# A change to a kernel

A Trainium2 kernel in Tile. Each change is traced through the code before it is run; then its result is given, and at the end why.

## The inputs

From the reference program:

~~~python
D_MODEL = 1024
BATCH = 1
SEQ = 256
DEPTH = 2
CTX_LEN = 256
GRID_W = 64
CONV_DIM = 512
CONV_K = 31
NA_HEADS = 8
HEAD_DIM = 64
NA_DIM = NA_HEADS * HEAD_DIM
NA_KH_MAX = 8
NA_KW = 16
ROPE_THETA = 10000.0
FFN_DIM = 2816
FFN_CONV_K = 3
N_BRANCH = 2
EPS = 1e-6
GLU_END = 2 * CONV_DIM
QKV_END = GLU_END + 3 * NA_DIM
IN_DIM = QKV_END + N_BRANCH * D_MODEL
N_MIXERS = 2
SB_HEADS = 16
SB_HEAD_DIM = D_MODEL // SB_HEADS
Q_BLOCK = 128
D_RNN = (D_MODEL * 5) // 4
LRU_BLOCKS = 10
LRU_BLOCK_W = D_RNN // LRU_BLOCKS
CONV_W = 4
LRU_C = 8.0
D_FF = ((8 * D_MODEL // 3 + 127) // 128) * 128
N_SUB = 3
MACARON_W = 0.5
N_SB_LAYERS = (DEPTH + 1) // 2
N_LRU_LAYERS = DEPTH // 2
_drawn_inputs = setup_inputs
def setup_inputs(seed=0):
    out = dict(first_inputs(seed))
    for name, value in second_inputs(seed + 1).items():
        if name != "x":
            out[name + "_2"] = value
    return out
def setup_inputs(seed=0):
    import zlib
    import numpy as np
    out = dict(_drawn_inputs(seed))
    spreads = {}
    factors = {'norm1_g': 8.0,
     'conv_dw_b': 6.096,
     'conv_ln_g': 8.0,
     'conv_ln_b': 8.0,
     'na_rpb': 8.0,
     'norm2_g': 5.443,
     'ffn_dw_b': 4.849,
     'lru_b_r_2': 7.524,
     'lru_b_i_2': 3.331,
     'final_norm_g_2': 2.803}
    for name, (base, spread) in spreads.items():
        noise = np.random.default_rng([zlib.crc32(name.encode()), seed]).standard_normal(out[name].shape)
        drawn = base * np.exp(spread * noise) if base else spread * noise
        out[name] = jnp.asarray(drawn.astype(out[name].dtype))
    for name, factor in factors.items():
        out[name] = (out[name] * factor).astype(out[name].dtype)
    return out
~~~

## The kernel

This version passes the check below. Parts that the changes do not touch are left out, as marked.

~~~python
import math
from contextlib import ExitStack
import numpy as np
import concourse.bass as bass
import concourse.tile as tile
from concourse import mybir
from concourse._compat import with_exitstack
F32 = mybir.dt.float32
F32R = mybir.dt.float32r
AF = mybir.ActivationFunctionType
ALU = mybir.AluOpType
AX = mybir.AxisListType
P = 128
D = 1024
T = 256
KD = 8
FFN = 2816
KF = 22
CK = 31
CPAD = 15
UW = T + 2 * CPAD
RNN = 1280
KR = 10
EPS = 1e-6
NEG = -1.0e30
N_HALVES = 562
FILL_NS = 15000
C_ID, C_ONE, C_R, C_U, C_TRI, C_COS, C_SIN = 0, 128, 256, 384, 512, 640, 896
NC_COLS = 1152
_VEC = [
# ... lines 31 to 38 left out
VO = {}
# ... lines 40 to 43 left out
NV_COLS = _o
class Weights:
    AHEAD_LOAD = 3
    AHEAD_SPLIT = 2
    def __init__(self, nc, pool_raw, pool_hl, dram):
        self.nc, self.pr, self.ph, self.dram = nc, pool_raw, pool_hl, dram
        self.pos = 0
        self.order = []
        self.raw = {}
        self.hl = {}
        self.n_load = 0
        self.n_split = 0
    def load_to(self, i):
        while self.n_load <= min(i, N_HALVES - 1):
            t = self.pr.tile([P, 1024], F32, tag="raw", name="raw")
            self.nc.sync.dma_start(out=t, in_=self.dram[self.n_load])
            self.raw[self.n_load] = t
            self.n_load += 1
    def split_to(self, i):
        while self.n_split <= min(i, N_HALVES - 1):
            self.load_to(self.n_split)
            r = self.raw.pop(self.n_split)
            h = self.ph.tile([P, 1024], F32R, tag="whi", name="whi")
            l = self.ph.tile([P, 1024], F32R, tag="wlo", name="wlo")
            self.nc.scalar.copy(h, r)
            self.nc.vector.tensor_tensor(l, r, h.bitcast(F32), op=ALU.subtract)
            self.hl[self.n_split] = (h, l)
            self.n_split += 1
            self.load_to(self.n_split + self.AHEAD_LOAD - 1)
    def block(self, key, r0, c0, n=1):
        half, o = divmod(self.pos, 8)
        assert o + n <= 8
        self.split_to(half + self.AHEAD_SPLIT)
        if o == 0:
            self.hl.pop(half - 1, None)
        h, l = self.hl[half]
        self.order.append((key, r0, c0, n))
        self.pos += n
        s = slice(o * P, (o + n) * P)
        return h[:, s], l[:, s]
@with_exitstack
def two_block_kernel(ctx: ExitStack, tc: tile.TileContext, order, xT_d, ctxT_d, wst, mv, vec_d, cst_d, rpb_d, wri_d, out_d):
    nc = tc.nc
    V, S, PE, G = nc.vector, nc.scalar, nc.tensor, nc.gpsimd
    one = ctx.enter_context(tc.tile_pool(name="one", bufs=1))
    praw = ctx.enter_context(tc.tile_pool(name="praw", bufs=4))
    phl = ctx.enter_context(tc.tile_pool(name="phl", bufs=3))
    pada = ctx.enter_context(tc.tile_pool(name="pada", bufs=4))
    ptmp = ctx.enter_context(tc.tile_pool(name="ptmp", bufs=8))
    pbig = ctx.enter_context(tc.tile_pool(name="pbig", bufs=2))
    psml = ctx.enter_context(tc.tile_pool(name="psml", bufs=6))
    pslot = ctx.enter_context(tc.tile_pool(name="pslot", bufs=1))
    pps = ctx.enter_context(tc.tile_pool(name="pps", bufs=6, space=bass.MemoryType.PSUM))
    cst = one.tile([P, NC_COLS], F32, name="cst")
    vec = one.tile([P, NV_COLS], F32, name="vec")
    xT = one.tile([P, KD, 2 * T], F32, name="xT")
    h_hi = one.tile([P, KD, 2 * T], F32R, name="h_hi")
    h_lo = one.tile([P, KD, 2 * T], F32R, name="h_lo")
    ssq = one.tile([P, 2 * T], F32, name="ssq")
    rstd = one.tile([P, 2 * T], F32, name="rstd")
    csil = one.tile([P, 24], F32, name="csil")
    crep = one.tile([P, 2, KD, 2, 16], F32, name="crep")
    mod = one.tile([P, 30 + 12, KD], F32, name="mod")
    eps_c = one.tile([P, 1], F32, name="eps_c")
    am = one.tile([P, 16, KD], F32, name="am")
    ident, ones = cst[:, C_ID:C_ID + P], cst[:, C_ONE:C_ONE + P]
    rmat, umat = cst[:, C_R:C_R + P], cst[:, C_U:C_U + P]
    cos_t, sin_t = cst[:, C_COS:C_COS + T], cst[:, C_SIN:C_SIN + T]
    def vcol(name, i, n=1):
        return vec[:, VO[name] + i:VO[name] + i + n]
    class Slots:
        def __init__(self, first, w, dt=F32):
            self.first, self.w, self.dt, self.t = first, w, dt, {}
        def __getitem__(self, i):
            per = 512 // self.w
            s = i // per
            if self.first + s >= 24:
                if not self.t:
                    self.t[0] = wide()
                return self.t[0][:, i * self.w:i * self.w + self.w]
            if s not in self.t:
                n = f"s{self.first + s}"
                self.t[s] = pslot.tile([P, 512], self.dt, tag=n, name=n)
            o = i % per * self.w
            return self.t[s][:, o:o + self.w]
    def wide():
        return pslot.tile([P, 2288], F32, tag="wide", name="wide")
    def tmp(w=512, dt=F32):
        return ptmp.tile([P, 512], dt, tag="tmp", name="tmp")[:, :w]
    def psum():
        return pps.tile([P, 512], F32, tag="ps", name="ps")
    W = Weights(nc, praw, phl, wst)
    order.append(W)
    mvq = []
    bg = []
    def pump(ns):
        while ns > 0 and bg:
            try:
                ns -= next(bg[0])
            except StopIteration:
                bg.pop(0)
    def finish(g):
        for _ in g:
            pass
        for lst in (bg, mvq):
            if g in lst:
                lst.remove(g)
    ada_loaded = {}
    ada_next = [2 * KD]
    def ada_first():
        for g in range(2):
            for k in range(KD):
                for h in range(2):
                    n = (g * KD + k) * 2 + h
                    if n < 24:
                        t = pslot.tile([P, 512], F32, tag=f"s{n}", name=f"s{n}")
                    elif n < 28:
                        if n == 24:
                            wd = wide()
                        t = wd[:, 512 * (n - 24):512 * (n - 23)]
                    else:
                        t = tmp()
                    nc.sync.dma_start(out=t, in_=mv[g, k, :, 512 * h:512 * h + 512])
                    ada_loaded[g * KD + k, h] = t
    def ada_load(n):
        while ada_next[0] < min(n, 30 * KD):
            g, k = divmod(ada_next[0], KD)
            t = pada.tile([P, 1024], F32, tag="ada", name="ada")
            nc.sync.dma_start(out=t, in_=mv[g, k])
            for h in range(2):
                ada_loaded[ada_next[0], h] = t[:, 512 * h:512 * h + 512]
            ada_next[0] += 1
    def matvec(g, cset, jobs):
        q = pps.tile([P, 512], F32, tag="mv", name="mv", bufs=1)
        for k in range(0, KD, 2):
            n = g * KD + k
            if g > 1:
                ada_load(n + 4)
            for e in range(2):
                for h in range(2):
                    r = 64 * h + 32 * e
                    PE.matmul(
                        q[r:r + 32, :], lhsT=crep[:, cset, k + e].rearrange("p a b -> p (a b)"),
                        rhs=ada_loaded.pop((n + e, h)), start=k == 0, stop=k == KD - 2,
                    )
            if g > 1:
                ada_load(n + 6)
            yield 900
        while fin:
            finalize()
        rows = pada.tile([P, 512], F32, tag="rows", name="rows", bufs=1)
        S.copy(rows, q)
        fin.append((g, rows, jobs))
    def finalize():
        g, rows, jobs = fin.pop(0)
        q = psum()
        for j in range(4):
            PE.transpose(q[:, j * P:j * P + P], rows[:, j * P:j * P + P], ident)
        qv = q.rearrange("p (j h e x) -> p h e j x", j=4, h=2, e=2)
        for v, slot, bcol in jobs:
            m = mod[:, slot, :].rearrange("p (h j) -> p h j", h=2)
            b = vec[:, bcol:bcol + KD].rearrange("p (h j) -> p h j", h=2)
            V.tensor_tensor(m, qv[:, :, 0, :, 16 * v], b, op=ALU.add)
            V.tensor_tensor(m, qv[:, :, 1, :, 16 * v], m, op=ALU.add)
    fin = []
    mv_tasks = {}
    for l in range(2):
        for j in range(6):
            jobs = [(0, l * 6 + j, VO["b_ada"] + 48 * l + 8 * j)]
            if l == 0 or j < 2:
                jobs.append((1, 30 + (j if l == 0 else 6 + j), VO["b_ada"] + 48 * l + 8 * j))
            mv_tasks[l * 6 + j] = matvec(l * 6 + j, 0, jobs)
    for l in range(2):
        for j in range(9):
            s = 12 + 9 * l + j
            mv_tasks[s] = matvec(s, 1, [(0, s, VO["mod_b"] + 72 * l + 8 * j)])
    def fill(steps):
        while steps > 0 and mvq:
            try:
                if next(mvq[0]):
                    steps -= 1
            except StopIteration:
                mvq.pop(0)
    hooks = []
    since = [0]
    def tick(pe_ns):
        if fin:
            finalize()
        if hooks:
            try:
                next(hooks[0])
            except StopIteration:
                hooks.pop(0)
        since[0] += pe_ns
        if since[0] > FILL_NS:
            since[0] -= FILL_NS
            fill(1)
    def drain_hooks():
        while hooks:
            tick(0)
    def need(*slots):
        for s in slots:
            finish(mv_tasks[s])
            while any(f[0] <= s for f in fin):
                finalize()
    def ss_add(k, t0, t1):
        x = xT[:, k, t0:t1]
        if k == 0:
            S.activation(ssq[:, t0:t1], x, AF.Square)
        else:
            q = tmp(t1 - t0)
            S.activation(q, x, AF.Square)
            V.tensor_tensor(ssq[:, t0:t1], ssq[:, t0:t1], q, op=ALU.add)
    def rsqrt(y, q, n, width):
        S.activation(y, q, AF.Abs_reciprocal_sqrt, scale=1.0 / width, bias=eps_c)
        v, t = tmp(n), tmp(n)
        V.tensor_scalar(v, q, -0.5 / width, -0.5 * EPS, op0=ALU.mult, op1=ALU.add)
        V.tensor_tensor(t, y, y, op=ALU.mult)
        V.tensor_tensor(t, t, v, op=ALU.mult)
        V.scalar_tensor_tensor(y, t, 1.5, y, op0=ALU.add, op1=ALU.mult)
    def rstd_of(t0, t1, steps=3):
        n = t1 - t0
        q = psum()
        PE.matmul(q[:, :n], lhsT=ones, rhs=ssq[:, t0:t1], start=True, stop=True)
        fill(steps)
        rsqrt(rstd[:, t0:t1], q[:, :n], n, D)
    lazy = []
    def norm_split(segs):
        def one_tile(k):
            for t0, t1, a, sh in segs:
                hp = tmp(t1 - t0)
                V.scalar_tensor_tensor(
                    hp, xT[:, k, t0:t1], a[:, k:k + 1], rstd[:, t0:t1], op0=ALU.mult, op1=ALU.mult
                )
                s = sh[:, k:k + 1]
                S.activation(h_hi[:, k, t0:t1], hp, AF.Identity, bias=s)
                V.scalar_tensor_tensor(
                    h_lo[:, k, t0:t1], hp, s, h_hi[:, k, t0:t1].bitcast(F32), op0=ALU.add, op1=ALU.subtract
                )
        assert not lazy
        lazy.extend((one_tile, k) for k in range(KD))
    def scaled(slot, sc, g):
        a = am[:, slot]
        V.scalar_tensor_tensor(a, sc, 1.0, g, op0=ALU.add, op1=ALU.mult)
        return a
    def mm3(q, wb, rh, rl, start, stop):
        wh, wl = wb
        PE.matmul(q, lhsT=wh, rhs=rh, start=start, stop=False)
        PE.matmul(q, lhsT=wh, rhs=rl, start=False, stop=False)
        PE.matmul(q, lhsT=wl, rhs=rh, start=False, stop=stop)
    def proj(key, cols, ks, rhs, n, evac, pump_ns, r0=0, group=1):
        i = 0
        while i < len(cols):
            part = cols[i:i + group]
            i += len(part)
            ns = len(part) * len(ks) * 3 * n * 0.425
            qs = [psum() for _ in part]
            for j, k in enumerate(ks):
                for _ in range(2 if j == 0 else 1):
                    if lazy:
                        f, kk = lazy.pop(0)
                        f(kk)
                for q, c in zip(qs, part):
                    rh, rl = rhs(k)
                    mm3(q[:, :n], W.block(key, r0 + k * P, c), rh, rl, j == 0, j == len(ks) - 1)
                if group > 1:
                    pump(pump_ns * group / len(ks))
            if group == 1:
                pump(pump_ns)
            for c, q in zip(part, qs):
                evac(c, q)
            tick(ns)
            group = 1
    def hrhs(t0, t1):
        return lambda k: (h_hi[:, k, t0:t1], h_lo[:, k, t0:t1])
    def split_out(hi, lo, src):
        S.copy(hi, src)
        V.tensor_tensor(lo, src, hi.bitcast(F32), op=ALU.subtract)
    def seg_view(ap, ns):
        return ap.rearrange("p (s t) -> p s t", s=ns)
    def mixer1(l, first_group):
# ... lines 325 to 327 left out
        key = ("w_in", l)
        upad = wide()[:, :4 * ns * UW].rearrange("p (i s t) -> p i s t", s=ns, t=UW)
        cacc = Slots(0, n_tok)
        qT, kT, vt = Slots(4, 512), Slots(8, 512), Slots(12, 512)
# ... lines 332 to 337 left out
        def glu_evac(c, q):
            if c < 512:
                pend[c] = q
                return
            sg = tmp(n_tok)
            S.activation(sg, q[:, :n_tok], AF.Sigmoid)
            i = (c - 512) // P
            V.tensor_tensor(
                upad[:, i, :, CPAD:CPAD + T], seg_view(pend.pop(c - 512)[:, :n_tok], ns), seg_view(sg, ns), op=ALU.mult
            )
        def conv_task():
            for i in range(4):
                acc = seg_view(cacc[i], ns)
                for t in range(CK):
                    w = vcol("conv_dw", (l * CK + t) * 4 + i)
                    src = upad[:, i, :, t:t + T]
                    if t == 0:
                        S.activation(acc, src, AF.Identity, scale=w, bias=vcol("conv_dw_b", l * 4 + i))
                    else:
                        V.scalar_tensor_tensor(acc, src, w, acc, op0=ALU.mult, op1=ALU.add)
                        yield n_tok * 1.04 + 130
        cols = [c for i in range(4) for c in (P * i, 512 + P * i)]
        proj(key, cols, range(KD), hrhs(0, n_tok), n_tok, glu_evac, 0, group=4 if first_group else 1)
        conv = conv_task()
        bg.insert(0, conv)
        def rope(dst):
            yield
            rp = psum()
            PE.matmul(rp[:, :T], lhsT=rmat, rhs=dst, start=True, stop=True)
            t1 = tmp(T)
            V.tensor_tensor(t1, rp[:, :T], sin_t, op=ALU.mult)
            t2 = tmp(T)
            V.tensor_tensor(t2, dst, cos_t, op=ALU.mult)
            V.tensor_tensor(dst, t1, t2, op=ALU.add)
        def q_evac(c, q):
            i = (c - 1024) // P
            S.activation(qT[i][:, :n_tok], q[:, :n_tok], AF.Copy, scale=0.125)
            hooks.append(rope(qT[i][:, :T]))
        def k_evac(c, q):
            i = (c - 1536) // P
            S.copy(kT[i], q)
            hooks.append(rope(kT[i][:, :T]))
        proj(key, [1024 + P * i for i in range(4)], range(KD), hrhs(0, n_tok), n_tok, q_evac, pz)
        proj(key, [1536 + P * i for i in range(4)], range(KD), hrhs(0, 2 * T), 2 * T, k_evac, pz)
        def v_half(half):
            qs = [psum() for _ in range(4)]
            for k in range(KD):
                wh, wl = W.block(key, k * P, 2048 + 256 * half, 2)
                for c in range(4):
                    tk = slice(P * c, P * c + P)
                    PE.matmul(qs[c][:, :T], lhsT=h_hi[:, k, tk], rhs=wh, start=k == 0, stop=False)
                    PE.matmul(qs[c][:, :T], lhsT=h_lo[:, k, tk], rhs=wh, start=False, stop=False)
                    PE.matmul(qs[c][:, :T], lhsT=h_hi[:, k, tk], rhs=wl, start=False, stop=k == KD - 1)
                pump(pz * 0.5)
                if k % 2:
                    tick(2600)
            for c in range(4):
                S.copy(vt[c][:, 256 * half:256 * half + 256], qs[c][:, :T])
        units = [(0, i, qc) for i in range(4) for qc in range(2)]
# ... lines 397 to 399 left out
        halves = [slice(0, 64), slice(64, P)]
        def stage_a(u):
            kind, i, qc = u
            tq = T * kind + P * qc
            qs = [psum() for _ in range(2)]
            for kc in ((0, 1) if kind == 0 else (1,)):
                o = kc * T if kind == 0 else 0
                for q, hp in zip(qs, halves):
                    PE.matmul(
                        q[:, o:o + T], lhsT=qT[i][hp, tq:tq + P], rhs=kT[i][hp, kc * T:kc * T + T], start=True, stop=True
                    )
            ss = []
            for e, q in enumerate(qs):
                if kind == 0:
                    b = psml.tile([P, T], F32, tag="rpb", name="rpb", bufs=2)
                    nc.sync.dma_start(out=b, in_=rpb_d[l, 2 * i + e, qc])
                    s = tmp()
                    S.copy(s[:, T:], q[:, T:])
                    V.tensor_tensor(s[:, :T], q[:, :T], b, op=ALU.add)
                else:
                    s = q[:, :T]
                ss.append(s)
            mxs = []
            for s in ss:
                mx = psml.tile([P, 1], F32, tag="mx", name="mx")
                V.tensor_reduce(mx, s, axis=AX.X, op=ALU.max, negate=True)
                mxs.append(mx)
            for e, s in enumerate(ss):
                p = s if kind == 0 else tmp(T)
                sm = psml.tile([P, 1], F32, tag="sm", name="sm")
                S.activation(p, s, AF.Exp, bias=mxs[e], accum_out=sm)
                probs[u, e] = p, sm
        def stage_n(u):
            for e in range(2):
                p, sm = probs[u, e]
                rc = psml.tile([P, 1], F32, tag="rc", name="rc")
                V.reciprocal(rc, sm)
                if e == 0:
                    S.activation(p, p, AF.Copy, scale=rc)
                else:
                    V.tensor_scalar(p, p, rc, None, op0=ALU.mult)
        def stage_b(u):
            kind, i, qc = u
            nch = 4 if kind == 0 else 2
            for e in range(2):
                p, _ = probs.pop((u, e))
                q = psum()
                for c in range(nch):
                    PE.transpose(q[:, c * P:c * P + P], p[:, c * P:c * P + P], ident)
                if qc == 0:
                    pts[kind, i, e] = pbig.tile([P, 4, T], F32, tag="pt", name="pt")
                S.copy(
                    pts[kind, i, e][:, :nch, qc * P:qc * P + P], q[:, :nch * P].rearrange("p (c q) -> p c q", q=P)
                )
        def stage_c(u):
            kind, i, qc = u
            if qc == 0:
                return
            pt = [pts.pop((kind, i, e)) for e in range(2)]
            o = pps.tile([P, 512], F32, tag="po", name="po", bufs=1)
            chs = range(4) if kind == 0 else range(2, 4)
            for j, c in enumerate(chs):
                for e in range(2):
                    hd = 2 * i + e
                    PE.matmul(
                        o[halves[e], :T], lhsT=vt[c][:, 64 * hd:64 * hd + 64], rhs=pt[e][:, j, :],
                        start=j == 0, stop=j == len(chs) - 1,
                    )
            ts = slice(T * kind, T * kind + T)
            split_out(a_hi[i][:, ts], a_lo[i][:, ts], o[:, :T])
        def unit_at(n):
            return units[n] if 0 <= n < len(units) else None
        v_half(0)
        drain_hooks()
        stage_a(units[0])
        v_half(1)
        stage_n(units[0])
        for n in range(1, len(units) + 2):
            if unit_at(n):
                stage_a(units[n])
            pump(500)
            if unit_at(n - 2):
                stage_b(units[n - 2])
                stage_c(units[n - 2])
            if unit_at(n):
                stage_n(units[n])
            tick(3400)
        gt = Slots(12, n_tok)
        def gate_evac(c, q):
            S.activation(gt[((c - 2560) // P) % 4], q[:, :n_tok], AF.Sigmoid)
        def na_evac(c, q):
            j = c // P
            V.tensor_tensor(m_st[j], q[:, :n_tok], gt[j % 4], op=ALU.mult)
        for jj in range(2):
            proj(key, [3584 + P * (4 * jj + j) for j in range(4)], range(KD), hrhs(0, n_tok), n_tok, gate_evac, pz)
            proj(("w_na_out", l), [P * (4 * jj + j) for j in range(4)], range(4),
                 lambda k: (a_hi[k], a_lo[k]), n_tok, na_evac, pz / 2)
        finish(conv)
        def conv_norm():
            def chan_sum(src):
                t = tmp(n_tok)
                V.tensor_tensor(t, src(0), src(1), op=ALU.add)
                V.tensor_tensor(t, t, src(2), op=ALU.add)
                V.tensor_tensor(t, t, src(3), op=ALU.add)
                return t
            t = chan_sum(lambda i: cacc[i])
            q = psum()
            PE.matmul(q[:, :n_tok], lhsT=ones, rhs=t, start=True, stop=True)
            for i in range(4):
                V.scalar_tensor_tensor(cacc[i], q[:, :n_tok], -1.0 / 512, cacc[i], op0=ALU.mult, op1=ALU.add)
            sq = [tmp(n_tok) for _ in range(4)]
            for i in range(4):
                S.activation(sq[i], cacc[i], AF.Square)
            t = chan_sum(lambda i: sq[i])
            yield
            q = psum()
            PE.matmul(q[:, :n_tok], lhsT=ones, rhs=t, start=True, stop=True)
            rsqrt(rstd[:, :n_tok], q[:, :n_tok], n_tok, 512)
            for i in range(4):
                V.tensor_tensor(cacc[i], cacc[i], rstd[:, :n_tok], op=ALU.mult)
            for i in range(4):
                t = tmp(n_tok)
                S.activation(t, cacc[i], AF.Silu,
                             scale=vcol("conv_ln_g", l * 4 + i), bias=vcol("conv_ln_b", l * 4 + i))
                sil.append(t)
            for i in range(4):
                split_out(c_hi[i], c_lo[i], sil[i])
        sil = []
        gt = Slots(24, n_tok)
        hooks.append(conv_norm())
        def cv_evac(c, q):
            j = c // P
            t = tmp(n_tok)
            V.tensor_tensor(t, q[:, :n_tok], gt[j % 4], op=ALU.mult)
            t2 = tmp(n_tok)
            V.tensor_tensor(t2, t, m_st[j], op=ALU.add)
            split_out(m_hi[j], m_lo[j], t2)
# ... lines 537 to 546 left out
    def residual(gates):
        def evac(c, q):
            j = c // P
            for t0, t1, g in gates:
                V.scalar_tensor_tensor(
                    xT[:, j, t0:t1], q[:, t0:t1], g[:, j:j + 1], xT[:, j, t0:t1], op0=ALU.mult, op1=ALU.add
                )
            ss_add(j, gates[0][0], gates[-1][1])
        return evac
    def conv_ffn(l):
# ... lines 557 to 593 left out
        for hf in range(22 // nk):
# ... lines 595 to 597 left out
            def down_evac(c, q):
                if hf == 22 // nk - 1:
                    return res(c, q)
                j = c // P
                for t0, t1, g in gates:
                    V.scalar_tensor_tensor(
                        xT[:, j, t0:t1], q[:, t0:t1], g[:, j:j + 1], xT[:, j, t0:t1], op0=ALU.mult, op1=ALU.add
                    )
            proj(("w_down", l), [P * j for j in range(KD)], range(nk), lambda k: (u_hi[k], u_lo[k]),
                 n_tok, down_evac, pz, r0=nk * hf * P)
    def sub_mod(l, j, what):
        return mod[:, 12 + 9 * l + 3 * j + what]
    def sub_norm(l, j):
        need(12 + 9 * l + 3 * j, 12 + 9 * l + 3 * j + 1)
        a = scaled(4, sub_mod(l, j, 1), vcol("norm_g_2", (l * 3 + j) * 8, 8))
        rstd_of(0, T)
        norm_split([(0, T, a, sub_mod(l, j, 0))])
    def sub_gate(l, j, half):
        need(12 + 9 * l + 3 * j + 2)
        g = am[:, 5]
        if half:
            V.tensor_scalar(g, sub_mod(l, j, 2), 1.0, 0.5, op0=ALU.add, op1=ALU.mult)
        else:
            V.tensor_scalar(g, sub_mod(l, j, 2), 1.0, None, op0=ALU.add)
        return [(0, T, g)]
    def swiglu(l, j, f):
        u_hi, u_lo = Slots(0, T, F32R), Slots(11, T, F32R)
        pend = {}
        def up_evac(c, q):
            i = c // P
            if i < 22:
                t = tmp(T)
                S.activation(t, q[:, :T], AF.Silu)
                pend[i] = t
                return
            u = tmp(T)
            V.tensor_tensor(u, q[:, :T], pend.pop(i - 22), op=ALU.mult)
            split_out(u_hi[i - 22], u_lo[i - 22], u)
        sub_norm(l, j)
        cols = [c for i in range(22) for c in (P * i, P * (22 + i))]
        proj(("ffn_w_gu_2", l, f), cols, range(KD), hrhs(0, T), T, up_evac, 700, group=4)
        res = residual(sub_gate(l, j, True))
        proj(("ffn_w_down_2", l, f), [P * i for i in range(KD)], range(22), lambda k: (u_hi[k], u_lo[k]),
             T, res, 2500)
    def stick_breaking(l, j):
        qT, kT = Slots(0, T), Slots(4, T)
        vt = Slots(8, 256)
        o_hi, o_lo = Slots(12, T, F32R), Slots(16, T, F32R)
        zt = Slots(20, 512)
        spd = wide()
        key = ("sb_w_qkv_2", 0)
        sub_norm(l, j)
        def q_evac(c, q):
            S.activation(qT[c // P], q[:, :T], AF.Copy, scale=0.125)
        def k_evac(c, q):
            S.copy(kT[(c - D) // P], q[:, :T])
        proj(key, [P * i for i in range(KD)], range(KD), hrhs(0, T), T, q_evac, 900, group=4)
        proj(key, [D + P * i for i in range(KD)], range(KD), hrhs(0, T), T, k_evac, 900)
        for part in range(4):
            qs = [psum() for _ in range(2)]
            for k in range(KD):
                wh, wl = W.block(key, k * P, 2048 + 256 * part, 2)
                for c in range(2):
                    tk = slice(P * c, P * c + P)
                    PE.matmul(qs[c][:, :T], lhsT=h_hi[:, k, tk], rhs=wh, start=k == 0, stop=False)
                    PE.matmul(qs[c][:, :T], lhsT=h_lo[:, k, tk], rhs=wh, start=False, stop=False)
                    PE.matmul(qs[c][:, :T], lhsT=h_hi[:, k, tk], rhs=wl, start=False, stop=k == KD - 1)
                pump(200)
            for c in range(2):
                S.copy(vt[4 * c + part], qs[c][:, :T])
        S.preload_act_table_set("natural_log_exp_and_others")
        zs, sps, ws = {}, {}, {}
        neg = spd[:, 2048:2048 + P]
        V.tensor_scalar(neg, cst[:, C_TRI:C_TRI + P], -NEG, NEG, op0=ALU.mult, op1=ALU.add)
        halves = [slice(0, 64), slice(64, P)]
        def stage_a(i):
            qs = [psum() for _ in range(2)]
            for q, hp in zip(qs, halves):
                PE.matmul(q[:, :T], lhsT=kT[i][hp, :P], rhs=qT[i][hp], start=True, stop=True)
                PE.matmul(q[:, T:T + P], lhsT=kT[i][hp, P:], rhs=qT[i][hp, P:], start=True, stop=True)
            for e, q in enumerate(qs):
                z = zt[2 * (i % 2) + e][:, :384]
                for o in (0, T):
                    V.tensor_tensor(z[:, o:o + P], q[:, o:o + P], neg, op=ALU.add)
                S.copy(z[:, P:T], q[:, P:T])
                az = tmp(384)
                S.activation(az, z, AF.Abs)
                S.activation(az, az, AF.Exp, scale=-1.0)
                S.activation(az, az, AF.Ln, bias=1.0)
                sp = tmp(384)
                V.scalar_tensor_tensor(sp, z, 0.0, az, op0=ALU.max, op1=ALU.add)
                zs[i, e], sps[i, e] = z, sp
        def stage_b(i):
            for e in range(2):
                z, sp = zs.pop((i, e)), sps.pop((i, e))
                q = psum()
                PE.matmul(q[:, :T], lhsT=umat, rhs=sp[:, :T], start=True, stop=True)
                PE.matmul(q[:, P:T], lhsT=ones, rhs=sp[:, T:], start=False, stop=True, skip_group_check=True)
                PE.matmul(q[:, T:384], lhsT=umat, rhs=sp[:, T:], start=True, stop=True, skip_group_check=True)
                d = spd[:, 384 * (2 * (i % 2) + e):384 * (2 * (i % 2) + e + 1)]
                V.tensor_tensor(d, z, q[:, :384], op=ALU.subtract)
                S.activation(d, d, AF.Exp)
                ws[i, e] = d
        def stage_c(i):
            o = pps.tile([P, 512], F32, tag="po", name="po", bufs=1)
            w = [ws.pop((i, e)) for e in range(2)]
            cs = [slice(64 * ((2 * i + e) % 4), 64 * ((2 * i + e) % 4) + 64) for e in range(2)]
            for e in range(2):
                PE.matmul(o[halves[e], :T], lhsT=vt[i // 2][:, cs[e]], rhs=w[e][:, :T], start=True, stop=True)
            for e in range(2):
                PE.matmul(o[halves[e], P:T], lhsT=vt[4 + i // 2][:, cs[e]], rhs=w[e][:, T:], start=False, stop=True,
                          skip_group_check=True)
            split_out(o_hi[i], o_lo[i], o[:, :T])
        for n in range(KD + 2):
            if n < KD:
                stage_a(n)
            if 0 <= n - 1 < KD:
                stage_b(n - 1)
            if 0 <= n - 2 < KD:
                stage_c(n - 2)
        res = residual(sub_gate(l, j, False))
        proj(("sb_w_o_2", 0), [P * i for i in range(KD)], range(KD), lambda k: (o_hi[k], o_lo[k]),
             T, res, 900, group=4)
    def rglru(l, j):
        xc, rg, ig, gt = Slots(0, T), Slots(5, T), Slots(10, T), Slots(15, T)
        wd = wide()
        wri = Slots(20, 512)
        for n in range(4):
            nc.sync.dma_start(out=wri[n], in_=wri_d[:, 512 * n:512 * n + 512])
        nc.sync.dma_start(out=wd[:, :512], in_=wri_d[:, 2048:])
        hxs = [wd[:, 512:771], wd[:, 1024:1283]]
        def wri_block(n):
            t = wri[n // 4] if n < 16 else wd
            return t[:, n % 4 * P:n % 4 * P + P]
        y_hi, y_lo = Slots(0, T, F32R), Slots(5, T, F32R)
        key = ("lru_w_in_2", 0)
        sub_norm(l, j)
        lam = vcol("lru_lambda", 0, KR)
        sc = [psml.tile([P, KR], F32, tag=f"lam{i}", name=f"lam{i}", bufs=1) for i in range(5)]
        e, t, t2, a, s8 = sc
        V.tensor_scalar(t, lam, -1.0, None, op0=ALU.mult)
        V.tensor_tensor(t2, lam, t, op=ALU.min)
        S.activation(e, t2, AF.Exp)
        V.tensor_scalar(t2, e, 2.0, None, op0=ALU.add)
        V.reciprocal(t2, t2)
        V.tensor_tensor(e, e, t2, op=ALU.mult)
        V.tensor_tensor(t2, e, e, op=ALU.mult)
        V.memset(a, 1.0 / 19)
        for c in (17, 15, 13, 11, 9, 7, 5, 3, 1):
            V.tensor_tensor(a, a, t2, op=ALU.mult)
            V.tensor_scalar(a, a, 1.0 / c, None, op0=ALU.add)
        V.tensor_tensor(a, a, e, op=ALU.mult)
        V.tensor_scalar(a, a, 2.0, None, op0=ALU.mult)
        V.scalar_tensor_tensor(a, t, 0.0, a, op0=ALU.max, op1=ALU.add)
        V.tensor_scalar(s8, a, -8.0, None, op0=ALU.mult)
        V.tensor_scalar(a, a, 8.0, None, op0=ALU.mult)
        p8 = a
        for i in range(2):
            V.memset(hxs[i][:, :3], 0.0)
        def xb_evac(c, q):
            i = (c - RNN) // P
            hx = hxs[i % 2]
            V.tensor_copy(hx[:, 3:3 + T], q[:, :T])
            x = xc[i]
            S.activation(x, hx[:, 0:T], AF.Identity, scale=vcol("lru_conv_w", i), bias=vcol("lru_conv_b", i))
            for tap in range(1, 4):
                V.scalar_tensor_tensor(
                    x, hx[:, tap:tap + T], vcol("lru_conv_w", tap * KR + i), x, op0=ALU.mult, op1=ALU.add
                )
            later.append(i)
            if len(later) > 1:
                gates_of(later.pop(0))
        def gates_of(i):
            q = psum()
            PE.matmul(q[:, :T], lhsT=wri_block(i), rhs=xc[i], start=True, stop=True)
            PE.matmul(q[:, T:], lhsT=wri_block(KR + i), rhs=xc[i], start=True, stop=True)
            S.activation(rg[i], q[:, :T], AF.Sigmoid, bias=vcol("lru_b_r", i))
            S.activation(ig[i], q[:, T:], AF.Sigmoid, bias=vcol("lru_b_i", i))
            V.tensor_tensor(ig[i], ig[i], xc[i], op=ALU.mult)
        later = []
        proj(key, [RNN + P * i for i in range(KR)], range(KD), hrhs(0, T), T, xb_evac, 600)
        gates_of(later.pop(0))
        def decay(i):
            S.activation(xc[i], rg[i], AF.Exp, scale=s8[:, i:i + 1])
            S.activation(rg[i], rg[i], AF.Tanh, scale=p8[:, i:i + 1])
            t = tmp(T)
            V.tensor_tensor(t, xc[i], xc[i], op=ALU.mult)
            V.scalar_tensor_tensor(rg[i], t, 1.0, rg[i], op0=ALU.add, op1=ALU.mult)
        def scan(i):
            S.activation(rg[i], rg[i], AF.Sqrt)
            V.tensor_tensor(ig[i], ig[i], rg[i], op=ALU.mult)
            V.tensor_tensor_scan(ig[i], xc[i], ig[i], initial=0.0, op0=ALU.mult, op1=ALU.add)
        def output(i, src):
            t = tmp(T)
            S.activation(t, src, AF.Gelu_apprx_tanh)
            y = tmp(T)
            V.tensor_tensor(y, t, ig[i], op=ALU.mult)
            split_out(y_hi[i], y_lo[i], y)
        def gate_evac(c, q):
            i = c // P
            if i < 6:
                V.tensor_copy(gt[i], q[:, :T])
            if i < 3:
                for n in range(4 * i, min(KR, 4 * i + 4)):
# ... lines 802 to 805 left out
            elif i == 5:
                for n in range(6):
                    output(n, gt[n])
            else:
                output(i, q[:, :T])
        proj(key, [P * i for i in range(KR)], range(KD), hrhs(0, T), T, gate_evac, 0)
        res = residual(sub_gate(l, j, False))
        proj(("lru_w_out_2", 0), [P * i for i in range(KD)], range(KR), lambda k: (y_hi[k], y_lo[k]),
             T, res, 900, group=4)
    with tc.manual_schedule():
        nc.sync.dma_start(out=vec, in_=vec_d)
        ada_first()
        nc.scalar.dma_start(out=xT[:, :, :T], in_=xT_d)
        nc.scalar.dma_start(out=xT[:, :, T:], in_=ctxT_d)
        nc.scalar.dma_start(out=cst, in_=cst_d)
        V.memset(eps_c, EPS)
        ada_load(2 * KD + 4)
        W.load_to(W.AHEAD_LOAD - 1)
        S.activation(csil, vec[:, :24], AF.Silu)
        for i, o in ((0, 0), (1, 8)):
            V.tensor_copy(crep[:, 0, :, i, :], csil[:, o:o + KD].unsqueeze(2).to_broadcast([P, KD, 16]))
            V.tensor_copy(crep[:, 1, :, i, :], csil[:, 16:24].unsqueeze(2).to_broadcast([P, KD, 16]))
        for k in range(KD):
            ss_add(k, 0, 2 * T)
        for l in range(2):
            need(l * 6, l * 6 + 1)
            if l == 0:
                mvq.extend(mv_tasks[s] for s in range(2, 30))
            n1 = vcol("norm1_g", 8 * l, 8)
            cs = 30 + 6 * l
            segs = [
                (0, T, scaled(0, mod[:, l * 6 + 1], n1), mod[:, l * 6]),
                (T, 2 * T, scaled(1, mod[:, cs + 1], n1), mod[:, cs]),
            ]
            rstd_of(0, 2 * T)
            norm_split(segs)
            mixer1(l, True)
            conv_ffn(l)
        rstd_of(0, T)
        for k in range(KD):
            V.scalar_tensor_tensor(
                xT[:, k, :T], xT[:, k, :T], vcol("final_norm_g", k), rstd[:, :T], op0=ALU.mult, op1=ALU.mult
            )
            ss_add(k, 0, T)
        for l in range(2):
            swiglu(l, 0, 0)
            (stick_breaking if l == 0 else rglru)(l, 1)
            swiglu(l, 2, 1)
        rstd_of(0, T)
        for k in range(KD):
            o = tmp(T)
            V.scalar_tensor_tensor(
                o, xT[:, k, :T], vcol("final_norm_g_2", k), rstd[:, :T], op0=ALU.mult, op1=ALU.mult
            )
            nc.sync.dma_start(out=out_d[k], in_=o)
        assert W.pos == 8 * N_HALVES, W.pos
def _constants():
# ... lines 863 to 867 left out
    for p in range(P):
        if first[p]:
            c[p + 16, C_R + p] = -1.0
        else:
            c[p - 16, C_R + p] = 1.0
    c[:, C_U:C_U + P] = i[:, None] >= i[None, :]
# ... lines 874 to 881 left out
def _rpb(rpb):
    t = np.arange(T)
    r, c = t // 64, t % 64
    start = np.clip(c - 8, 0, 48)
    inside = (c[None, :] >= start[:, None]) & (c[None, :] < start[:, None] + 16)
    dr = r[None, :] - r[:, None] + 7
    dc = np.clip(c[None, :] - c[:, None] + 15, 0, 30)
    out = np.where(inside, rpb[:, :, dr, dc], np.float32(NEG))
    return np.ascontiguousarray(out.reshape(2, 8, 2, P, T))
def kernel(**inputs):
# ... lines 892 to 905 left out
    mv = np.concatenate([
        a["w_ada"].reshape(2, KD, P, 6, D).transpose(0, 3, 1, 2, 4).reshape(12, KD, P, D),
        a["mod_w_2"].reshape(2, KD, P, 9, D).transpose(0, 3, 1, 2, 4).reshape(18, KD, P, D),
    ])
    wri = np.concatenate([a["lru_w_r_2"][0], a["lru_w_i_2"][0]]).transpose(1, 0, 2).reshape(P, 20 * P)
# ... lines 911 to 916 left out
    args = [nc.dram_tensor(f"in_{n}", s, F32, kind="ExternalInput").ap() for n, s in shapes.items()]
    args.append(nc.dram_tensor("out_0", (KD, P, T), F32, kind="ExternalOutput").ap())
    order = []
    with _tile.TileContext(nc) as tc:
        two_block_kernel(tc, order, *args)
    def mat(key):
        w = a[key[0]]
        for i in key[1:]:
            w = w[i]
        return w
# ... lines 927 to 929 left out
    for key, r0, c0, n in order[0].order:
        if key not in mats:
# ... lines 932 to 941 left out
~~~

## The check

Each version is built for the chip and then run in the instruction-level simulator with its race detector on. The run must end, and the outputs must be finite and agree with the reference within bounds. A version can fail by a data race, a semaphore race, a deadlock, NaN or inf, wrong values, a read of memory that it has not written, or a refusal by the build. The simulator fills memory that was never written with NaN and refuses most reads of bytes that still belong to an earlier tile. Tile gives a tile its slot at its first write; tiles of one tag take their slots in the order in which the code first writes them, while other ready work may be reordered; a deadlock over slots is found when the kernel is built.

## Change 1, to the kernel above

~~~diff
--- before.py
+++ after.py
@@ -93,7 +93,7 @@
     pbig = ctx.enter_context(tc.tile_pool(name="pbig", bufs=2))
     psml = ctx.enter_context(tc.tile_pool(name="psml", bufs=6))
     pslot = ctx.enter_context(tc.tile_pool(name="pslot", bufs=1))
-    pps = ctx.enter_context(tc.tile_pool(name="pps", bufs=6, space=bass.MemoryType.PSUM))
+    pps = ctx.enter_context(tc.tile_pool(name="pps", bufs=5, space=bass.MemoryType.PSUM))
     cst = one.tile([P, NC_COLS], F32, name="cst")
     vec = one.tile([P, NV_COLS], F32, name="vec")
     xT = one.tile([P, KD, 2 * T], F32, name="xT")
@@ -174,7 +174,7 @@
                 ada_loaded[ada_next[0], h] = t[:, 512 * h:512 * h + 512]
             ada_next[0] += 1
     def matvec(g, cset, jobs):
-        q = pps.tile([P, 512], F32, tag="mv", name="mv", bufs=1)
+        q = pps.tile([P, 512], F32, tag="mv", name="mv", bufs=2)
         for k in range(0, KD, 2):
             n = g * KD + k
             if g > 1:
@@ -263,9 +263,10 @@
         V.scalar_tensor_tensor(y, t, 1.5, y, op0=ALU.add, op1=ALU.mult)
     def rstd_of(t0, t1, steps=3):
         n = t1 - t0
+        fill(1)
         q = psum()
         PE.matmul(q[:, :n], lhsT=ones, rhs=ssq[:, t0:t1], start=True, stop=True)
-        fill(steps)
+        fill(steps - 1)
         rsqrt(rstd[:, t0:t1], q[:, :n], n, D)
     lazy = []
     def norm_split(segs):
@@ -474,13 +475,14 @@
         stage_a(units[0])
         v_half(1)
         stage_n(units[0])
-        for n in range(1, len(units) + 2):
+        for n in range(1, len(units) + 3):
+            if unit_at(n - 3):
+                stage_c(units[n - 3])
+            if unit_at(n - 2):
+                stage_b(units[n - 2])
             if unit_at(n):
                 stage_a(units[n])
-            pump(500)
-            if unit_at(n - 2):
-                stage_b(units[n - 2])
-                stage_c(units[n - 2])
+            pump(700)
             if unit_at(n):
                 stage_n(units[n])
             tick(3400)
@@ -643,8 +645,6 @@
         qT, kT = Slots(0, T), Slots(4, T)
         vt = Slots(8, 256)
         o_hi, o_lo = Slots(12, T, F32R), Slots(16, T, F32R)
-        zt = Slots(20, 512)
-        spd = wide()
         key = ("sb_w_qkv_2", 0)
         sub_norm(l, j)
         def q_evac(c, q):
@@ -666,72 +666,70 @@
             for c in range(2):
                 S.copy(vt[4 * c + part], qs[c][:, :T])
         S.preload_act_table_set("natural_log_exp_and_others")
-        zs, sps, ws = {}, {}, {}
-        neg = spd[:, 2048:2048 + P]
+        sps, ws = {}, {}
+        wd = wide()
+        zt = [wd[:, 768 * e:768 * e + 768] for e in range(2)]
+        neg = wd[:, 1536:1536 + P]
         V.tensor_scalar(neg, cst[:, C_TRI:C_TRI + P], -NEG, NEG, op0=ALU.mult, op1=ALU.add)
+        neg2 = neg.unsqueeze(1).to_broadcast([P, 2, P])
+        spd = [xT[:, 3 * e:3 * e + 3, T:] for e in range(2)]
+        dt = [Slots(20, 512), Slots(22, 512)]
         halves = [slice(0, 64), slice(64, P)]
+        def rows3(ap):
+            return ap.rearrange("p (a t) -> p a t", t=T)
+        def pairs(ap):
+            return ap.rearrange("p (a t) -> p a t", t=P)
         def stage_a(i):
-            qs = [psum() for _ in range(2)]
-            for q, hp in zip(qs, halves):
-                PE.matmul(q[:, :T], lhsT=kT[i][hp, :P], rhs=qT[i][hp], start=True, stop=True)
-                PE.matmul(q[:, T:T + P], lhsT=kT[i][hp, P:], rhs=qT[i][hp, P:], start=True, stop=True)
-            for e, q in enumerate(qs):
-                z = zt[2 * (i % 2) + e][:, :384]
-                for o in (0, T):
-                    V.tensor_tensor(z[:, o:o + P], q[:, o:o + P], neg, op=ALU.add)
-                S.copy(z[:, P:T], q[:, P:T])
-                az = tmp(384)
-                S.activation(az, z, AF.Abs)
-                S.activation(az, az, AF.Exp, scale=-1.0)
-                S.activation(az, az, AF.Ln, bias=1.0)
-                sp = tmp(384)
-                V.scalar_tensor_tensor(sp, z, 0.0, az, op0=ALU.max, op1=ALU.add)
-                zs[i, e], sps[i, e] = z, sp
+            qa, qb = psum(), psum()
+            for e, hp in enumerate(halves):
+                PE.matmul(qa[:, T * e:T * e + T], lhsT=kT[i][hp, :P], rhs=qT[i][hp], start=True, stop=True)
+            for e, hp in enumerate(halves):
+                PE.matmul(qb[:, P * e:P * e + P], lhsT=kT[i][hp, P:], rhs=qT[i][hp, P:], start=True, stop=True)
+            z = zt[i % 2]
+            za, zb = pairs(z[:, :512]), pairs(z[:, 512:])
+            V.tensor_tensor(za[:, 0::2], pairs(qa)[:, 0::2], neg2, op=ALU.add)
+            S.copy(za[:, 1::2], pairs(qa)[:, 1::2])
+            V.tensor_tensor(zb, pairs(qb[:, :T]), neg2, op=ALU.add)
+            sp = spd[i % 2]
+            S.activation(sp, rows3(z), AF.Abs)
+            S.activation(sp, sp, AF.Exp, scale=-1.0)
+            S.activation(sp, sp, AF.Ln, bias=1.0)
+            V.scalar_tensor_tensor(sp, rows3(z), 0.0, sp, op0=ALU.max, op1=ALU.add)
         def stage_b(i):
-            for e in range(2):
-                z, sp = zs.pop((i, e)), sps.pop((i, e))
-                q = psum()
-                PE.matmul(q[:, :T], lhsT=umat, rhs=sp[:, :T], start=True, stop=True)
-                PE.matmul(q[:, P:T], lhsT=ones, rhs=sp[:, T:], start=False, stop=True, skip_group_check=True)
-                PE.matmul(q[:, T:384], lhsT=umat, rhs=sp[:, T:], start=True, stop=True, skip_group_check=True)
-                d = spd[:, 384 * (2 * (i % 2) + e):384 * (2 * (i % 2) + e + 1)]
-                V.tensor_tensor(d, z, q[:, :384], op=ALU.subtract)
-                S.activation(d, d, AF.Exp)
-                ws[i, e] = d
+            sp, z = spd[i % 2], zt[i % 2]
+            qa, qb = psum(), psum()
+            PE.matmul(qa, lhsT=umat, rhs=sp[:, 0:2], start=True, stop=True)
+            PE.matmul(pairs(qa)[:, 1::2], lhsT=ones, rhs=sp[:, 2].rearrange("p (a t) -> p a t", t=P),
+                      start=False, stop=True, skip_group_check=True)
+            PE.matmul(qb[:, :T], lhsT=umat, rhs=sp[:, 2], start=True, stop=True)
+            da, db = dt[i % 2][0], dt[i % 2][1][:, :T]
+            V.tensor_tensor(da, z[:, :512], qa, op=ALU.subtract)
+            V.tensor_tensor(db, z[:, 512:], qb[:, :T], op=ALU.subtract)
+            S.activation(da, da, AF.Exp)
+            S.activation(db, db, AF.Exp)
+            ws[i] = da, db
         def stage_c(i):
             o = pps.tile([P, 512], F32, tag="po", name="po", bufs=1)
-            w = [ws.pop((i, e)) for e in range(2)]
+            da, db = ws.pop(i)
             cs = [slice(64 * ((2 * i + e) % 4), 64 * ((2 * i + e) % 4) + 64) for e in range(2)]
             for e in range(2):
-                PE.matmul(o[halves[e], :T], lhsT=vt[i // 2][:, cs[e]], rhs=w[e][:, :T], start=True, stop=True)
+                PE.matmul(o[halves[e], :T], lhsT=vt[i // 2][:, cs[e]], rhs=da[:, T * e:T * e + T], start=True, stop=True)
             for e in range(2):
-                PE.matmul(o[halves[e], P:T], lhsT=vt[4 + i // 2][:, cs[e]], rhs=w[e][:, T:], start=False, stop=True,
-                          skip_group_check=True)
+                PE.matmul(o[halves[e], P:T], lhsT=vt[4 + i // 2][:, cs[e]], rhs=db[:, P * e:P * e + P],
+                          start=False, stop=True, skip_group_check=True)
             split_out(o_hi[i], o_lo[i], o[:, :T])
         for n in range(KD + 2):
+            if 0 <= n - 2 < KD:
+                stage_c(n - 2)
+            if 0 <= n - 1 < KD:
+                stage_b(n - 1)
             if n < KD:
                 stage_a(n)
-            if 0 <= n - 1 < KD:
-                stage_b(n - 1)
-            if 0 <= n - 2 < KD:
-                stage_c(n - 2)
+            tick(3700)
         res = residual(sub_gate(l, j, False))
         proj(("sb_w_o_2", 0), [P * i for i in range(KD)], range(KD), lambda k: (o_hi[k], o_lo[k]),
              T, res, 900, group=4)
-    def rglru(l, j):
-        xc, rg, ig, gt = Slots(0, T), Slots(5, T), Slots(10, T), Slots(15, T)
-        wd = wide()
-        wri = Slots(20, 512)
-        for n in range(4):
-            nc.sync.dma_start(out=wri[n], in_=wri_d[:, 512 * n:512 * n + 512])
-        nc.sync.dma_start(out=wd[:, :512], in_=wri_d[:, 2048:])
-        hxs = [wd[:, 512:771], wd[:, 1024:1283]]
-        def wri_block(n):
-            t = wri[n // 4] if n < 16 else wd
-            return t[:, n % 4 * P:n % 4 * P + P]
-        y_hi, y_lo = Slots(0, T, F32R), Slots(5, T, F32R)
-        key = ("lru_w_in_2", 0)
-        sub_norm(l, j)
+    def lambda_rates():
         lam = vcol("lru_lambda", 0, KR)
         sc = [psml.tile([P, KR], F32, tag=f"lam{i}", name=f"lam{i}", bufs=1) for i in range(5)]
         e, t, t2, a, s8 = sc
@@ -752,6 +750,21 @@
         V.tensor_scalar(s8, a, -8.0, None, op0=ALU.mult)
         V.tensor_scalar(a, a, 8.0, None, op0=ALU.mult)
         p8 = a
+        return s8, p8
+    def rglru(l, j):
+        xc, rg, ig, gt = Slots(0, T), Slots(5, T), Slots(10, T), Slots(15, T)
+        wd = wide()
+        wri = Slots(20, 512)
+        for n in range(4):
+            nc.sync.dma_start(out=wri[n], in_=wri_d[:, 512 * n:512 * n + 512])
+        nc.sync.dma_start(out=wd[:, :512], in_=wri_d[:, 2048:])
+        hxs = [wd[:, 512:771], wd[:, 1024:1283]]
+        def wri_block(n):
+            t = wri[n // 4] if n < 16 else wd
+            return t[:, n % 4 * P:n % 4 * P + P]
+        y_hi, y_lo = Slots(0, T, F32R), Slots(5, T, F32R)
+        key = ("lru_w_in_2", 0)
+        sub_norm(l, j)
         for i in range(2):
             V.memset(hxs[i][:, :3], 0.0)
         def xb_evac(c, q):
@@ -765,7 +778,7 @@
                     x, hx[:, tap:tap + T], vcol("lru_conv_w", tap * KR + i), x, op0=ALU.mult, op1=ALU.add
                 )
             later.append(i)
-            if len(later) > 1:
+            if len(later) > 2:
                 gates_of(later.pop(0))
         def gates_of(i):
             q = psum()
@@ -776,12 +789,13 @@
             V.tensor_tensor(ig[i], ig[i], xc[i], op=ALU.mult)
         later = []
         proj(key, [RNN + P * i for i in range(KR)], range(KD), hrhs(0, T), T, xb_evac, 600)
-        gates_of(later.pop(0))
+        while later:
+            gates_of(later.pop(0))
         def decay(i):
             S.activation(xc[i], rg[i], AF.Exp, scale=s8[:, i:i + 1])
             S.activation(rg[i], rg[i], AF.Tanh, scale=p8[:, i:i + 1])
             t = tmp(T)
-            V.tensor_tensor(t, xc[i], xc[i], op=ALU.mult)
+            S.activation(t, xc[i], AF.Square)
             V.scalar_tensor_tensor(rg[i], t, 1.0, rg[i], op0=ALU.add, op1=ALU.mult)
         def scan(i):
             S.activation(rg[i], rg[i], AF.Sqrt)
@@ -827,6 +841,7 @@
             V.tensor_copy(crep[:, 1, :, i, :], csil[:, 16:24].unsqueeze(2).to_broadcast([P, KD, 16]))
         for k in range(KD):
             ss_add(k, 0, 2 * T)
+        s8, p8 = lambda_rates()
         for l in range(2):
             need(l * 6, l * 6 + 1)
             if l == 0:
~~~

### Trace

1. Hunks in order.
- Pool: `pps` goes from bufs 6 to 5, tag `mv` from 1 to 2 banks, `po` stays at 1.
- `rstd_of`: one fill step moves ahead of `psum()`.
- `mixer1` unit loop: order becomes c(n-3), b(n-2), a(n), with range len+3.
- `stick_breaking`: scores of both heads go into shared banks `qa` and `qb`; z lives in `wide`, sp in the context half of `xT`, weights in slots 20 to 23; loop order is c, b, a, plus a `tick`.
- `lambda_rates` is hoisted to the start.
- `rglru`: gate lag goes from 1 to 2; one square moves to ScalarE.

2. Banks. `ps` 5 + `mv` 2 + `po` 1 = 8, exactly the PSUM. The heaviest `ps` holder in the printed code is `v_half`: four `qs` open across all k, while `tick(2600)` may run `finalize` and a `rope` hook, each taking one bank and reading it out at once. 4 + 1 = 5. The `finalize` bank is read by VectorE before `rope` needs it, and neither waits on `v_half`. `proj` with group=4 holds four and then evacuates; `glu_evac` keeps one in `pend` afterwards. No cycle.

3. `rstd_of`. `fill(1)` advances a `matvec`, which may call `finalize`; that takes one `ps` bank and releases it before the `q = psum()` that follows. steps=3 becomes 1 + 2. Closed.

4. Unit loop. Is `pt` (2 slots) still free in time? Unit 0 (qc 0): b at n=2 allocates two. Unit 1 (qc 1): b at n=3, c at n=4. Unit 2 (qc 0): b at n=4, after c(1) in the same trip, so both `pt` tiles have had their last reader written first. Last trip: n = len+2 gives c(len-1), so every unit finishes. Live tmps: at a(n) the probs of n-1 remain (2) and a(n) adds 2, fewer than before, since b(n-2) has popped its two. `sm` is read by `stage_n` in the same trip.

5. Stick-breaking storage. z: `zt[e]` covers 768 columns, `neg` 1536 to 1663, under 2288. sp: `xT[:, 0:3, T:]` and `xT[:, 3:6, T:]`, each [128, 3, 256]. Does anything in the second block read the context half? `residual(sub_gate(...))` uses `[(0, T, g)]`, and `rstd_of(0, T)`, `norm_split` and `ss_add` all stop at T. Those bytes are dead. Weights: `dt[0]` = s20, s21; `dt[1]` = s22, s23; `o_lo` ends at s19.

6. Arithmetic for i=0. `qa` columns 0–255 hold head 0, keys 0–127, all queries; 256–511 hold head 1. `qb` has 128 columns per head for keys 128–255 and queries 128–255. The mask goes on `pairs(qa)[:, 0::2]`, chunks 0 and 2, the diagonals, and on both chunks of `qb`. Right. In `stage_b`, `umat` starts all 512 columns, then `ones` adds `sp[:, 2]` to chunks 1 and 3, with their bits set by the first matmul, so it accumulates. `qb` gets `umat` on `sp[:, 2]`. `stage_c` reads `da` at T*e and `db` at P*e, which agrees.

7. Operand shape. `PE.matmul(qa, lhsT=umat, rhs=sp[:, 0:2], ...)` gives a [128, 512] output and a [128, 2, 256] moving operand: equal 512 elements, partitions from dim 0. The Trainium skill does not say that the ranks must agree; nothing is settled here.

8. Parities. Trip n=2: c(0) reads dt[0]; b(1) reads z and sp of parity 1 and writes dt[1]; a(2) writes z and sp of parity 0, last read by b(0) in trip 1. Trip n=9: c(7) only. The `ps` banks, two for b, two for a and one for `finalize`, total five and are read promptly.

9. Row tiles in `stage_a`. The removed code had `qs = [psum() for _ in range(2)]` with `zip(qs, halves)`, so head 0 (partitions 0–63) and head 1 (64–127) wrote different banks. The new code is `for e, hp in enumerate(halves): PE.matmul(qa[:, T * e:T * e + T], lhsT=kT[i][hp, :P], rhs=qT[i][hp], ...)`. The contraction is 64 rows, starting at partition 0 for e=0 and 64 for e=1: two different row tiles of the array. Both outputs span all 128 partitions of the one bank `qa`. Do disjoint columns save it? The Trainium skill's PSUM page says that different row tiles cannot access one bank at the same time, that two such TensorE writes of one tiling mode into one bank × quadrant raise `PSUM_COLLISION`, and that this guard goes by bank, not address.

10. Does anything order the pair? The two matmuls are adjacent on the PE queue, with no instruction of another engine between them whose result the second needs. The Trainium skill's TensorE page says matmuls on distinct row groups run concurrently, about 4 ns apart, so in-order start and completion does not separate 256-column streams. Tile gives two TensorE instructions queue order only. The `qb` pair repeats the case with 128 columns. Both are met on every trip 0 to 7.

11. Do other places share this? `mixer1` `stage_a` keeps one bank per half. `stage_c` in both mixers writes `o[halves[e]]` with full 128-row contraction, so only column tiles differ, which may share a bank. `matvec` likewise uses column positions with full rows. The overlap is new with this change.

12. `lambda_rates`. `vec` is loaded before it; `s8` and `p8` become closure names in the outer function, assigned before `rglru` runs. The `lam0` to `lam4` tags have bufs=1 and no other user in print, so the values survive. `e` and `t2` are scratch.

13. `rglru`. With `len(later) > 2`, gates of i run two evacuations later; `xc[i]` has its own 256 columns, and `while later` drains the last two. `S.activation(t, xc[i], AF.Square)` writes the same value. The lines left out in `gate_evac` cannot be checked.

14. Weighing. Storage, slots, loop ends and arithmetic hold. What stands is step 9: two row tiles write bank `qa`, then `qb`, back to back with nothing between them. The values would be right if the writes were serial, so the doubt is whether the check sees the overlap; a PSUM bank conflict counts there as a data race. The forecast is a race at the first `stage_a` of `stick_breaking`.

Verdict before the run: it fails with a data race (chance of passing: 35 in 100).

### Result

The version failed with a data race.

~~~text
PsumBankConflict: PSUM bank conflict (core 0): PE WRITE(ps_14896) and the earlier PE WRITE(ps_14896) both use PSUM bank 6, partitions 0-31, and nothing orders them: the earlier instruction is PE instruction #8920 and engine PE is only synchronized with PE instructions through #8847. PSUM collision: two Tensor Engine matmuls from different row tiles (stationary operands at SBUF partitions 0 and 64, tiling mode 64x128) write the same PSUM bank quadrant (partitions 0-127 and 0-127) without ordering. The PE array runs different row tiles of one tiling mode concurrently; on trn2 this is NRT error 1004 (PSUM_COLLISION) at 4 or more fp32 columns per matmul and silently wrong sums at 1-2 columns.
Prior Instruction I-14898 :  PE Matmult out=[dt.float32@ps_14896_set:[[512, 128], [1, 256]]] in=[dt.float32@s0_14206_set:[[512, 64], [1, 256]], dt.float32@s4_14396_set:[[512, 64], [1, 128]]] start_tensor_calc=True stop_tensor_calc=True tile_size=(64, 128) tile_position=(0, 0) 
Current Instruction I-14899 :  PE Matmult out=[dt.float32@ps_14896_set+256:[[512, 128], [1, 256]]] in=[dt.float32@s0_14206_set+32768:[[512, 64], [1, 256]], dt.float32@s4_14396_set+32768:[[512, 64], [1, 128]]] start_tensor_calc=True stop_tensor_calc=True tile_size=(64, 128) tile_position=(64, 0)  update:S[PE_49]+=2
~~~

## Trying a fix

Step 9 found this. I-14898 at `tile_position=(0, 0)` and I-14899 at `(64, 0)` are the two `qa` matmuls of `stage_a`, both writing `ps_14896` in bank 6; the second starts at column 256. Each head needs its own bank for `qa` and `qb` scores alike.

~~~diff
--- before.py
+++ after.py
@@ -672,5 +672,4 @@
         neg = wd[:, 1536:1536 + P]
         V.tensor_scalar(neg, cst[:, C_TRI:C_TRI + P], -NEG, NEG, op0=ALU.mult, op1=ALU.add)
-        neg2 = neg.unsqueeze(1).to_broadcast([P, 2, P])
         spd = [xT[:, 3 * e:3 * e + 3, T:] for e in range(2)]
         dt = [Slots(20, 512), Slots(22, 512)]
@@ -681,14 +680,13 @@
             return ap.rearrange("p (a t) -> p a t", t=P)
         def stage_a(i):
-            qa, qb = psum(), psum()
-            for e, hp in enumerate(halves):
-                PE.matmul(qa[:, T * e:T * e + T], lhsT=kT[i][hp, :P], rhs=qT[i][hp], start=True, stop=True)
-            for e, hp in enumerate(halves):
-                PE.matmul(qb[:, P * e:P * e + P], lhsT=kT[i][hp, P:], rhs=qT[i][hp, P:], start=True, stop=True)
+            qs = [psum() for _ in range(2)]
+            for q, hp in zip(qs, halves):
+                PE.matmul(q[:, :T], lhsT=kT[i][hp, :P], rhs=qT[i][hp], start=True, stop=True)
+                PE.matmul(q[:, T:T + P], lhsT=kT[i][hp, P:], rhs=qT[i][hp, P:], start=True, stop=True)
             z = zt[i % 2]
-            za, zb = pairs(z[:, :512]), pairs(z[:, 512:])
-            V.tensor_tensor(za[:, 0::2], pairs(qa)[:, 0::2], neg2, op=ALU.add)
-            S.copy(za[:, 1::2], pairs(qa)[:, 1::2])
-            V.tensor_tensor(zb, pairs(qb[:, :T]), neg2, op=ALU.add)
+            for e, q in enumerate(qs):
+                for o, zo in ((0, T * e), (T, 512 + P * e)):
+                    V.tensor_tensor(z[:, zo:zo + P], q[:, o:o + P], neg, op=ALU.add)
+                S.copy(z[:, T * e + P:T * e + T], q[:, P:T])
             sp = spd[i % 2]
             S.activation(sp, rows3(z), AF.Abs)
~~~

Each bank now receives scores from one row tile only. Two banks are still taken per `stage_a`, so the five `ps` banks hold. The six chunk writes cover all 768 columns of z in the layout that `stage_b` reads: head chunks at 0 and 256, late keys at 512 and 640. The remaining risk is a fault that the stop hid, in the strided `ones` matmul, sp in `xT`, or `rglru` with its left-out lines. Chance of passing: 87 in 100.

The patched version passed the check.

The run confirms that one bank per head removes the conflict and that the whole program, with the `sp[:, 0:2]` operand and `rglru`, passes the check; the patched version was not run on a chip. The patch cures the fault without an added wait. It gives up part of the merging: four mask additions and two copies per `stage_a` replace two additions and one copy. The merged softplus and `stage_b` stay. The printed code shows no further place to mend, and no run tested another hunk alone.

## Why change 1 failed

The deciding rule stands in the message and in the Trainium skill's PSUM page: different row tiles of one tiling mode must not write one bank × quadrant at the same time, and neither disjoint columns nor queue order separates them. Before the change, `qs = [psum() for _ in range(2)]` with `zip(qs, halves)` gave each head a bank of its own. A chip would be harmed: each matmul writes 256 or 128 columns, and at 4 or more the skill page reports error 1004.

The trace in hindsight. Step 9 decided it, by setting the removed per-head banks against the shared `qa`; step 10 closed the ordering. The bank sum 5 + 2 + 1 = 8, the `pt` timing, the parities and the last trips (len+2, and n=9 with c(7) only) recount correctly. The doubt in step 14, whether the check sees the overlap, is settled: it does. The operand shape that step 7 left open, and the stick-breaking stages after the failing pair, ran in the patched version and passed. Step 13 left the hidden part of `gate_evac` open; it is still not printed, but the patched version passed with it.

To carry over. When a change makes matmuls from different row tiles of one tiling mode, such as contractions over partitions 0–63 and 64–127, write the same quadrant of one PSUM bank, give each row tile a bank of its own or see that a wait or an explicit drain orders the writes, since disjoint columns and queue order do not separate such row tiles.
